# A change to a kernel

A Trainium2 kernel in raw Bass. Each change is traced through the code before it is run; then its result is given, and at the end why.

## The inputs

From the reference program:

~~~python
D_MODEL = 1024
BATCH = 1
SEQ = 512
DEPTH = 1
CTX_LEN = 256
GRID_W = 64
FOURIER_W = 512
FOURIER_GROUPS = 8
RWKV_W = D_MODEL - FOURIER_W
HEAD = 64
N_HEADS = RWKV_W // HEAD
N_DIR = 2
DECAY_RANK = 64
ICLR_RANK = 64
GATE_RANK = 128
D_FF = 2816
RWKV_PROJ_W = 3 * RWKV_W + N_DIR * DECAY_RANK + N_DIR * ICLR_RANK + GATE_RANK
PROJ_W = FOURIER_W + RWKV_PROJ_W
NORM_EPS = 1e-6
GN_EPS = 64e-5
KK_EPS = 1e-12
N_HEADS_2 = 8
HEAD_DIM = 64
D_ATT = N_HEADS_2 * HEAD_DIM
WIN_ROWS_MAX = 8
WIN_COLS = 16
D_CONV = 512
CONV_WIDTH = 31
N_GROUPS = 4
EXPERTS_PER_GROUP = 8
N_EXPERTS = N_GROUPS * EXPERTS_PER_GROUP
TOP_K_IN_GROUP = 2
D_EXPERT = 512
MOE_BLOCK = 128
NEG_INF = -1e30
Q0 = 0
K0 = Q0 + D_ATT
V0 = K0 + D_ATT
GLU0 = V0 + D_ATT
GA0 = GLU0 + 2 * D_CONV
GB0 = GA0 + D_MODEL
D_IN = GB0 + D_MODEL
_drawn_inputs = setup_inputs
def setup_inputs(seed=0):
    out = dict(first_inputs(seed))
    for name, value in second_inputs(seed + 1).items():
        if name != "x":
            out[name + "_2"] = value
    return out
def setup_inputs(seed=0):
    import zlib
    import numpy as np
    out = dict(_drawn_inputs(seed))
    spreads = {}
    factors = {'ctx': 3.136,
     'c_ctx': 5.579,
     'norm1_g': 2.714,
     'norm2_g': 3.098,
     'decay_w2': 8.0,
     'iclr_a2': 5.759,
     'k_k': 8.0,
     'k_a': 5.389,
     'gn_g': 8.0,
     'gn_b': 8.0,
     'fourier_g': 4.579,
     'ffn_conv_b': 6.745,
     'ctx_2': 3.907,
     'b_mod_2': 6.845,
     'norm_mix_2': 8.0,
     'rpb_2': 8.0,
     'conv_b_2': 8.0,
     'conv_ln_g_2': 8.0,
     'conv_ln_b_2': 8.0,
     'norm_ffn_2': 4.977,
     'b_router_group_2': 8.0,
     'b_router_expert_2': 8.0,
     'final_norm_2': 2.832}
    for name, (base, spread) in spreads.items():
        noise = np.random.default_rng([zlib.crc32(name.encode()), seed]).standard_normal(out[name].shape)
        drawn = base * np.exp(spread * noise) if base else spread * noise
        out[name] = jnp.asarray(drawn.astype(out[name].dtype))
    for name, factor in factors.items():
        out[name] = (out[name] * factor).astype(out[name].dtype)
    return out
~~~

## The kernel

This version passes the check below. Parts that the changes do not touch are left out, as marked.

~~~python
import numpy as np
import concourse.bass as bass
import concourse.mybir as mybir
from concourse.alu_op_type import AluOpType as ALU
ACT = mybir.ActivationFunctionType
F32 = mybir.dt.float32
I32 = mybir.dt.int32
U32 = mybir.dt.uint32
AX = mybir.AxisListType.X
ADD, SUB, MUL, MAX = ALU.add, ALU.subtract, ALU.mult, ALU.max
P = 128
D, KD = 1024, 8
SEQ, CTX = 512, 256
ALL = CTX + SEQ
GRID_W, ROWS = 64, SEQ // 64
CH, KC = 512, 4
HEAD = 64
CHUNK = 64
N_CTX, N_CHUNK = CTX // CHUNK, ALL // CHUNK
D_FF = 2816
# ... lines 21 to 28 stand in the diff
RING, SLOT = 4, 2048
def columns(fields):
    at, out = 0, {}
    for name, n in fields:
# ... lines 33 to 57 left out
def shape_constants():
# ... lines 59 to 65 left out
    c[:, CAT["causal"]:][:, :256] = causal.reshape(P, 256)
# ... lines 67 to 69 left out
    c[:, CAT["chunk_start"]:][:, :ALL] = (np.arange(ALL) % CHUNK != 0)[None]
    c[:, CAT["before"]:][:, :128] = p[:, None] < p[None]
    start = np.clip(t * 0 + p[:, None] % 64 - 8, 0, GRID_W - 16)
    inside = (t >= start) & (t < start + 16)
    c[:, CAT["pair_mask"]:][:, :64] = inside[:, ::-1]
    c[:, CAT["pair_neg"]:][:, :64] = np.where(inside, 0, NEG)[:, ::-1]
    c[:, CAT["expert_id"]:][:, :32] = np.arange(32)[None]
# ... lines 77 to 85 stand in the diff
    return np.stack([2 * tok + i % 2, tok], 2).astype(np.int32).reshape(P, 16)
def fourier_constants():
    t = np.arange(SEQ)
    ang = 2 * np.pi * (np.outer(t, t) % SEQ) / SEQ
    seq = np.stack([np.cos(ang), -np.sin(ang)]) / np.sqrt(SEQ)
    j = np.arange(64)
    a64 = 2 * np.pi * (np.outer(j, j) % 64) / 64
    chan = np.zeros((P, 2, P))
# ... lines 94 to 145 left out
        "w_o": tiled(one["w_o_2"][0], 256),
        "w_router": tiled(np.concatenate([one["w_router_group_2"][0], one["w_router_expert_2"][0]], 1), 36)[0],
# ... lines 148 to 152 left out
class Core:
    def __init__(self, nc, d, out):
        self.nc, self.d, self.out = nc, d, out
        self.mem = nc.alloc_sbuf_tensor("mem", [P, 53100], F32)
        self.bank = [nc.alloc_psum_tensor(f"bank{i}", [P, 512], F32) for i in range(8)]
        self.vec = self.mem[:, 0:N_COL]
        self.const = self.mem[:, N_COL:N_COL + N_CONST]
        at = N_COL + N_CONST
# ... lines 161 to 164 left out
        self.silu = [self.mem[:, at + 16 * b:at + 16 * b + 16] for b in range(2)]
        at += 32
        self.ring_at = at
# ... lines 168 to 170 left out
        self.free_at = at
        self.w_loaded = [nc.alloc_semaphore(f"weights_loaded_{i}") for i in range(RING)]
        self.freed = {}
        self.stream = []
# ... lines 175 to 178 left out
    def sem(self, name):
        s = self.named.pop(name, None) or self.nc.alloc_semaphore(name)
        self.live.append(s)
        return s
# ... lines 183 to 189 left out
    def c(self, name, i=0, n=128):
        return self.const[:, CAT[name] + i:CAT[name] + i + n]
    def at(self, words, n):
        assert self.free_at + words + n <= 53100, (self.free_at + words + n)
        return self.mem[:, self.free_at + words:self.free_at + words + n]
    def slot(self, g, n=SLOT):
# ... lines 196 to 202 left out
    def number(self, name, tile):
        return self.place[name, tile]
    def frees(self, numbers, sem, per=1):
# ... lines 206 to 210 left out
    def send_weights(self, sp, upto=None):
        while self.sent < (len(self.stream) if upto is None else upto):
# ... lines 213 to 218 left out
            src = self.stream[g]
            sp.dma_start(self.slot(g, src.shape[1]), src).then_inc(self.w_loaded[g % RING], 16)
            self.sent += 1
def load_stage(k):
    nc, landed = k.nc, k.sem("parameters_landed")
# ... lines 224 to 234 left out
    for kt in range(KD):
# ... lines 236 to 246 left out
def mod_slot_by_product(k, pool, name, g, silu, acc, tmp, t, step, count):
# ... lines 248 to 252 left out
    tmp = tmp.rearrange("p (k m) -> p k m", k=KD)
    c = silu[:, t:2 * KD:2].rearrange("p (k m) -> p k m", m=1).broadcast_to([P, KD, 256])
    pool.tensor_tensor(tmp, w, c, MUL).then_inc(step[0], 1)
    for half in (4, 2, 1):
# ... lines 257 to 264 left out
        last = pe.matmul(bank[0:16, :], k.c("pick", 15 - j, 16), x, start=j == 0, stop=j == len(pieces) - 1)
# ... lines 266 to 268 left out
        last = pe.matmul(bank[:, 16 * q:16 * q + 16], rows[0:16, P * q:P * q + P], k.c("ident", 0, 16)[0:16],
                         start=True, stop=True)
# ... lines 271 to 286 left out
def mod_first_stage(k, x_load):
# ... lines 288 to 290 left out
    tmp, rows = k.at(12288, 2048), k.at(14336, 512)
# ... lines 292 to 298 left out
    with nc.Block("mod_first") as block:
# ... lines 300 to 316 left out
        def _(pe):
            for i in range(4):
                pe.wait_ge(dve_acc, dve_jobs.index((2 * i + 1, 1)) + 1)
                pe.wait_ge(pool_acc, pool_jobs.index((2 * i, 1)) + 1)
# ... lines 321 to 325 left out
            mod_turn(k, pe, k.bank[1], rows).then_inc(turned, 1)
        @block.vector
        def _(dve):
# ... lines 329 to 332 left out
            value = mod_add_bias(k, dve, k.bank[1], 0, 0, 0, 0, 4, added, 0)
            mod_add_bias(k, dve, k.bank[1], 0, 0, 1, 4, 4, added, value)
def norm_stage(k, name, src, dst, parts, gain, shift, work, tiles=KD, first=None, loads=None, mod2=None, experts=None):
    nc = k.nc
    landed = k.sem(name + "_landed") if loads else None
    if mod2:
        pieces, rows = mod2
        mod_summed, mod_rows, mod_turned, mod_added = (k.sem("mod2_" + n) for n in ("summed", "rows", "turned", "added"))
    width = parts[-1][0] + parts[-1][1]
    squares = k.at(work, 2 * width).rearrange("p (n w) -> p n w", n=2)
    rstd = k.at(work + 2 * width, width)
    gains = k.small[:, 0:2 * tiles].rearrange("p (k n) -> p k n", n=2)
    sq, used, rt, rs, scaled, gained, shifted = (k.sem(f"{name}_{s}") for s in (
        "square_ready", "square_used", "root_ready", "rstd_ready", "scaled", "gain_ready", "shifted"))
    with nc.Block(name) as block:
        @block.sync
        def _(sp):
            for to, src_dram in loads or ():
# ... lines 351 to 358 stand in the diff
        def _(act):
            if first is not None:
                act.wait_ge(*first)
            for kt in range(tiles):
                if kt >= 2:
                    act.wait_ge(used, kt - 1)
                act.activation(squares[:, kt % 2], src[:, kt], ACT.Square).then_inc(sq, 1)
            act.wait_ge(used, tiles)
            for a, n, b in parts:
                act.activation(rstd[:, a:a + n], k.bank[b][:, 0:n], ACT.Sqrt, bias=k.v("eps_norm"),
                               scale=1.0 / (tiles * P)).then_inc(rt, 1)
            if mod2:
                act.wait_ge(mod_summed, 1)
                act.activation(rows[0:16], k.bank[2][0:16, :], ACT.Copy).then_inc(mod_rows, 1)
            if shift:
                for kt in range(tiles):
                    for i, (a, n, b) in enumerate(parts):
                        act.wait_ge(scaled, kt * len(parts) + i + 1)
                        act.activation(dst[:, kt, a:a + n], dst[:, kt, a:a + n], ACT.Identity,
                                       bias=shift(kt, i)).then_inc(shifted, 1)
        @block.tensor
        def _(pe):
# ... lines 381 to 386 left out
            if mod2:
                mod_contract(k, pe, k.bank[2], pieces).then_inc(mod_summed, 1)
                pe.wait_ge(mod_rows, 1)
                mod_turn(k, pe, k.bank[3], rows).then_inc(mod_turned, 1)
        @block.vector
        def _(dve):
# ... lines 393 to 408 left out
            if mod2:
                dve.wait_ge(mod_turned, 1)
                value = mod_add_bias(k, dve, k.bank[3], 1, 0, 0, 0, 12, mod_added, 0)
                mod_add_bias(k, dve, k.bank[3], 1, 0, 1, 12, 4, mod_added, value)
def in_proj_stage(k, h, u, pad_rkv, convs, acc):
# ... lines 414 to 419 left out
    rows = acc[:, 4096:4608]
# ... lines 421 to 486 left out
def key_stage(k, kf, kk_out, wd, ad, lora, sig, a, scratch, store, lora_load):
    nc = k.nc
    sq, summed, rt, rs, kraw, kk, stored, landed = (k.sem("key_" + s) for s in (
# ... lines 490 to 636 left out
def scan_stage(k, A, R, K, B, vf, Y, chunk_decay, work):
    nc = k.nc
    off = [work]
    def buf(n=1):
        off[0] += 512 * n
        x = k.at(off[0] - 512 * n, 512 * n)
        return x.rearrange("p (n c) -> p n c", n=n)
# ... lines 644 to 659 left out
    block_of = lambda q, h: slice(64 * (2 * q + h), 64 * (2 * q + h) + 64)
# ... lines 661 to 672 left out
    with nc.Block("scan") as block:
# ... lines 674 to 845 left out
        def _(dve):
# ... lines 847 to 862 left out
            for it in range(N_CHUNK + 1):
# ... lines 864 to 885 left out
                if solve and j >= N_CTX:
                    dve.wait_ge(s["y_mm"], with_r(j + 1))
                    for d in range(2):
# ... lines 889 to 891 left out
                        first = j < N_CTX + (N_CHUNK - N_CTX) // 2
# ... lines 893 to 956 left out
                dve.tensor_tensor(rw[:, ct], Y[:, ct], k.bank[ct][:, :], MUL).then_inc(s["done"], 1)
# ... lines 958 to 983 left out
class Residual:
    def __init__(self, k, name, per, tiles_of, rhs, gate, x, dst, banks=(0, 1, 2, 3), mod=None, rhs_ready=None):
        self.k, self.per, self.tiles_of, self.rhs, self.gate, self.x, self.dst = k, per, tiles_of, rhs, gate, x, dst
        self.banks, self.mod, self.rhs_ready = [k.bank[b] for b in banks], mod, rhs_ready
        self.summed, self.done = k.sem(name + "_summed"), k.sem(name + "_done")
# ... lines 989 to 992 left out
    def products(self, pe):
        k = self.k
        for m in range(KD):
            if m >= 4:
                pe.wait_ge(self.done, m - 3)
# ... lines 998 to 1010 left out
    def additions(self, dve):
        k, mod = self.k, self.mod
        for m in range(KD):
            dve.wait_ge(self.summed, self.per * (m + 1))
            dve.scalar_tensor_tensor(out=self.dst[:, m], in0=self.banks[m % 4][:, :], scalar=self.gate(m), in1=self.x[:, m],
                                     op0=MUL, op1=ADD).then_inc(self.done, 1)
# ... lines 1017 to 1029 stand in the diff
        @block.vector
        def _(dve):
            r.additions(dve)
def halves(k, name):
    def pieces(m):
        g = k.number(name, m // 2)
        w = k.slot(g).rearrange("p (k m) -> p k m", k=KD)
        return [(g, [(w[:, kt, P * (m % 2):P * (m % 2) + P], kt) for kt in range(KD)])]
    return pieces
def ffn_stage(k, h, hidden, work, down_args, mod):
    nc = k.nc
    NP = 3
# ... lines 1042 to 1044 left out
    s = {n: k.sem("ffn_" + n) for n in ("zeroed", "up_mm", "padded", "tap", "tapped", "silu", "hidden")}
    k.frees([k.number("w_up", m) for m in range(KF)], s["up_mm"])
    k.frees_later([k.number("w_down", g) for g in range(16)], "w_down_summed", 1)
    down = Residual(k, "w_down", 2, *down_args, banks=(6, 7, 0, 1), mod=mod, rhs_ready=s["hidden"])
    flat = lambda x: x.rearrange("p r c -> p (r c)")
    with nc.Block("ffn_up") as block:
# ... lines 1051 to 1054 left out
        def _(pool):
            pool.memset(k.at(work, NP * 2 * PADW), 0.0).then_inc(s["zeroed"], 1)
# ... lines 1057 to 1087 left out
        def _(dve):
# ... lines 1089 to 1092 left out
            for m in range(KF):
                dve.wait_ge(s["padded"], m + 1)
                for i in range(9):
                    for h2 in range(2):
                        t = m + KF * h2
                        a = acc[:, m % 2, h2]
                        src = pad[:, m % NP, h2, i // 3:i // 3 + ROWS, i % 3:i % 3 + GRID_W]
# ... lines 1100 to 1110 left out
def block_one(k):
# ... lines 1112 to 1118 left out
    norm_stage(k, "norm1", x0, h, [(0, CTX, 0), (CTX, SEQ, 1)],
               gain=lambda i: [(m1[:, 8:16, 1 - i], k.v("norm1_g", 0, 8))],
               shift=lambda kt, i: m1[:, kt, 1 - i:2 - i], work=12288, first=(x_landed, 16))
# ... lines 1122 to 1134 left out
    zeros = [rp[:, :, 0:SEQ + 2:SEQ + 1]] + [p[:, :, a:b] for p in (kp, vp) for a, b in ((0, 1), (CTX + 1, CTX + 3), (771, 772))]
# ... lines 1136 to 1152 left out
    landed = k.sem("mix_loads_landed")
    loads = [(g2, d["gate_g2"]), (k.at(4096, 2048), d["seq_dft"][0]), (k.at(6144, 2048), d["seq_dft"][1]),
# ... lines 1155 to 1164 left out
    norm_stage(k, "norm2", x1, h2, [(0, SEQ, 0)], gain=lambda i: [(m1[:, 32:40, 0], k.v("norm2_g", 0, 8))],
               shift=lambda kt, i: m1[:, 24 + kt, 0:1], work=0)
# ... lines 1167 to 1169 left out
    def down(m):
        out = []
        for half in range(2):
            g = k.number("w_down", 2 * m + half)
            w = k.slot(g, 11 * P).rearrange("p (k m) -> p k m", k=11)
            out.append((g, [(w[:, i], 11 * half + i) for i in range(11)]))
        return out
    ffn_stage(k, h2, hidden, 11264, (down, hidden, lambda m: m1[:, 40 + m, 0:1], x1, x2), mod_sums)
    src = three(0, KD, ALL)
# ... lines 1179 to 1192 left out
    for i, (g, _, _) in enumerate(units):
# ... lines 1194 to 1298 left out
def attention_stage(k, q, kf, v_tok, att, work_bias, work_s, work_p):
    nc = k.nc
    NB = 3
    NS = 14
# ... lines 1303 to 1308 left out
    landed = [k.sem(f"att_bias_landed_{i}") for i in range(2)]
# ... lines 1310 to 1435 left out
def merge_stage(k, att, conv, gate_a, gate_b, mix):
    nc = k.nc
    s = {n: k.sem("merge_" + n) for n in ("summed", "a", "b", "mix")}
# ... lines 1439 to 1441 left out
    with nc.Block("merge") as block:
# ... lines 1443 to 1446 left out
        def _(pe):
            for m in range(KD):
# ... lines 1449 to 1454 left out
                for n, rhs in enumerate((att, conv)):
                    w = k.slot(ga + n).rearrange("p (k m) -> p k m", k=4)
# ... lines 1457 to 1461 left out
        def _(dve):
            for m in range(KD):
                dve.wait_ge(s["summed"], m + 1)
                dve.tensor_tensor(gate_a[:, m], gate_a[:, m], k.bank[2 * (m % 4)][:, :], MUL).then_inc(s["a"], 1)
                dve.tensor_tensor(gate_b[:, m], gate_b[:, m], k.bank[2 * (m % 4) + 1][:, :], MUL).then_inc(s["b"], 1)
# ... lines 1467 to 1473 stand in the diff
        n = int(np.prod(dims))
        off[0] += n
        x = k.at(off[0] - n, n)
        if len(dims) == 2:
            return x.rearrange("p (a b) -> p a b", a=dims[0])
        if len(dims) == 3:
            return x.rearrange("p (a b c) -> p a b c", a=dims[0], b=dims[1])
        return x
    L, tie, one_g, ex, pg = buf(4, 36), buf(4, 8), buf(4, 4), buf(4, 4), buf(4, 1)
    top = [buf(4, 1), buf(4, 1)]
    gmax, least, total = buf(4, 1), buf(4, 1), buf(4, 1)
# ... lines 1485 to 1511 stand in the diff
        @block.tensor
        def _(pe):
            for tt in range(4):
                for kt in range(KD):
                    last = pe.matmul(k.bank[0][:, 36 * tt:36 * tt + 36], h[:, kt, P * tt:P * tt + P],
                                     w_router[:, kt], start=kt == 0, stop=kt == KD - 1)
            last.then_inc(s["logits"], 1)
            for tt in range(4):
                if tt:
                    pe.wait_ge(s["rows"], tt)
# ... lines 1522 to 1525 left out
            pe.wait_ge(s["rank_in"], 1)
# ... lines 1527 to 1532 left out
            last.then_inc(s["rank"], 1)
        @block.scalar
        def _(act):
            for tt in range(4):
# ... lines 1537 to 1539 left out
                act.activation(tok_rows[:, tt % 2, 0:512], k.bank[2][:, :], ACT.Copy)
                act.activation(tok_rows[:, tt % 2, 512:1024], k.bank[3][:, :], ACT.Copy).then_inc(s["rows"], 1)
            act.wait_ge(s["step"], route_steps["group_shifted"])
            act.activation(ex, ex, ACT.Exp).then_inc(s["exped"], 1)
            act.wait_ge(s["step"], route_steps["pair_shifted"])
# ... lines 1545 to 1551 stand in the diff
                                        ids[:, i], None).then_inc(s["scattered"], 16)
        @block.vector
        def _(dve):
            def step(ins):
                n_step[0] += 1
                ins.then_inc(s["step"], 1)
                dve.wait_ge(s["step"], n_step[0])
            def over(x, n):
                return x.broadcast_to([P, 4, n])
# ... lines 1561 to 1568 left out
            dve.wait_ge(s["logits"], 1)
# ... lines 1570 to 1574 left out
            logits = L[:, :, 4:36].rearrange("p a (g e) -> p a g e", g=4)
# ... lines 1576 to 1586 left out
            for i in range(2):
                for tt in range(4):
                    g = one_g[:, tt, :].rearrange("p (g e) -> p g e", e=1).broadcast_to([P, 4, 8])
                    e = one_e[i][:, tt, :].rearrange("p (g e) -> p g e", g=1).broadcast_to([P, 4, 8])
                    step(dve.tensor_tensor(X[i][:, tt].rearrange("p (g e) -> p g e", g=4), g, e, MUL))
            dve.tensor_tensor(M, X[0], X[1], ADD).then_inc(s["rank_in"], 1)
            dve.wait_ge(s["exped"], 2)
            step(dve.tensor_reduce(total, ex, AX, ADD))
            step(dve.reciprocal(pg, total))
            step(dve.tensor_scalar(total, top[1], 1.0, None, ADD))
            step(dve.reciprocal(total, total))
            step(dve.tensor_tensor(total, total, pg, MUL))
# ... lines 1599 to 1613 stand in the diff
            step(dve.tensor_tensor(tmp, j_tile, flat, ADD))
# ... lines 1615 to 1866 stand in the diff
    s = {n: k.sem("combine_" + n) for n in ("first", "both", "turned", "done")}
    landed = [k.sem(f"combine_landed_{tt}") for tt in range(4)]
    with nc.Block("combine") as block:
        @block.sync
        def _(sp):
            for tt in range(4):
                src = y_dram[2 * P * tt:2 * P * (tt + 1)].rearrange("(p c) w -> p (c w)", c=2)
                sp.dma_start(yr[:, tt].rearrange("p c w -> p (c w)"), src).then_inc(landed[tt], 16)
        @block.vector
        def _(dve):
            for tt in range(4):
                dve.wait_ge(landed[tt], 16)
                dve.tensor_scalar(yr[:, tt, 0], yr[:, tt, 0], weights[:, tt, 0:1], None, MUL).then_inc(s["first"], 1)
                dve.wait_ge(s["first"], tt + 1)
                dve.scalar_tensor_tensor(out=yr[:, tt, 0], in0=yr[:, tt, 1], scalar=weights[:, tt, 1:2], in1=yr[:, tt, 0],
                                         op0=MUL, op1=ADD).then_inc(s["both"], 1)
            for kt in range(KD):
                dve.wait_ge(s["turned"], kt + 1)
                dve.scalar_tensor_tensor(out=x[:, kt], in0=k.bank[kt % 4][:, :], scalar=gate(kt), in1=x[:, kt],
                                         op0=MUL, op1=ADD).then_inc(s["done"], 1)
        @block.tensor
        def _(pe):
            pe.wait_ge(s["both"], 4)
            for kt in range(KD):
                if kt >= 4:
                    pe.wait_ge(s["done"], kt - 3)
# ... lines 1893 to 1895 left out
def block_two(k, src):
# ... lines 1897 to 1900 left out
    m2 = k.mod[1]
    hm = three(6144, KD, ALL)
    norm_stage(k, "norm_mix", src, hm, [(0, CTX, 0), (CTX, SEQ, 1)],
               gain=lambda i: [(m2[:, 8:16, 1 - i], k.v("norm_mix", 0, 8))],
               shift=lambda kt, i: m2[:, kt, 1 - i:2 - i], work=18432)
# ... lines 1906 to 1910 left out
    att = three(32896, 4, SEQ)
    attention_stage(k, q, kf, v_tok, att, 6144, 7936, 34944)
    mix = three(34944, 8, SEQ)
# ... lines 1914 to 1937 stand in the diff
    return out
def order_of_use(k):
    for g in range(8):
        k.put("ada1", g)
    order = [*range(8, 16), *range(4, 8), 16, 17, 18, *range(4)]
    for i, m in enumerate(order):
# ... lines 1944 to 1967 left out
def build(nc, d, out, only_first=False):
# ... lines 1969 to 1974 left out
    stored = k.sem("result_stored")
# ... lines 1976 to 1991 left out
~~~

## The check

Each version is built for the chip and then run in the instruction-level simulator with its race detector on. The run must end, and the outputs must be finite and agree with the reference within bounds. A version can fail by a data race, a semaphore race, a deadlock, NaN or inf, wrong values, a read of memory that it has not written, or a refusal by the build. The simulator fills memory that was never written with NaN and refuses most reads of bytes that still belong to an earlier tile.

## Change 1, to the kernel above

~~~diff
--- before.py
+++ after.py
@@ -21,8 +21,11 @@
 KF = D_FF // P
 N_EXP, N_GRP, PER_GRP, D_EXP = 32, 4, 8, 512
 N_PAIR = SEQ * 2
-OVER = 7
-N_BLK = N_EXP + OVER
+SUBROWS = 64
+OVER = 15
+N_TURN = N_EXP // 2
+OVER_TURNS = (OVER + 1) // 2
+N_COLS = N_TURN + OVER_TURNS
 DECAY_SCALE = -float(np.exp(-0.5))
 NEG = -1e30
 MOD_BESIDE = [range(0, 3), range(3, 6), range(6, 10), range(10, 14), range(14, 18), range(18, 21), range(21, 24), ()]
@@ -77,9 +80,9 @@
     c[:, CAT["pick"] + 15] = 1
     return c
 def blank_table():
-    t = np.zeros((P, N_BLK, 2), np.int32)
-    t[:, :, 0] = N_PAIR + np.arange(P * N_BLK).reshape(P, N_BLK)
-    return t.reshape(P, -1)
+    t = np.zeros((N_COLS * P, 2), np.int32)
+    t[:, 0] = N_PAIR + np.arange(N_COLS * P)
+    return t.reshape(16, -1)
 def row_ids():
     p, i = np.arange(P)[:, None], np.arange(8)[None]
     tok = p + P * (i // 2)
@@ -351,8 +354,7 @@
                 sp.dma_start(to, src_dram).then_inc(landed, 16)
             k.send_weights(sp)
             if experts:
-                experts.send_gate_up(sp, 0, 0)
-                experts.send_down(sp, 0, 0)
+                experts.send(sp, 6, 9)
             if loads:
                 sp.wait_ge(landed, 16 * len(loads))
         @block.scalar
@@ -1017,13 +1019,15 @@
             for g in MOD_BESIDE[m] if mod else ():
                 for t in range(2 if g < 8 else 1):
                     mod_slot(k, dve, "ada2", g, k.silu[1], mod[t][:, 256 * g:256 * g + 256], t, self.mod_step, self.mod_acc)
-def residual_stage(k, name, *args):
+def residual_stage(k, name, *args, experts=None):
     nc = k.nc
     r = Residual(k, name, *args)
     with nc.Block(name) as block:
         @block.sync
         def _(sp):
             k.send_weights(sp)
+            if experts:
+                experts.send(sp, 0, 6)
         @block.tensor
         def _(pe):
             r.products(pe)
@@ -1467,7 +1471,7 @@
                 dve.wait_ge(s["a"], m + 1)
                 dve.wait_ge(s["b"], m + 1)
                 dve.tensor_tensor(mix[:, m], gate_a[:, m], gate_b[:, m], ADD).then_inc(s["mix"], 1)
-def route_stage(k, h, weights, table, h_dram, table_dram, w_router, ids, work, experts):
+def route_stage(k, h, weights, table, h_dram, table_dram, w_router, ids, work, at_rows):
     nc = k.nc
     off = [work]
     def buf(*dims):
@@ -1485,27 +1489,28 @@
     picked, masked, part = buf(4, 8), buf(4, 8), buf(4, 4, 8)
     one_e = [buf(4, 8), buf(4, 8)]
     X = [buf(4, 32), buf(4, 32)]
-    M, dest, tmp = buf(4, 32), buf(4, 32), buf(4, 32)
-    j_tile, count, extra, upto = buf(4, 32), buf(32), buf(32), buf(32)
+    M, tmp = buf(4, 32), buf(4, 32)
+    rank, rank_j, upto = buf(160), buf(160), buf(32)
+    per = lambda x: x[:, 0:128].rearrange("p (a n) -> p a n", a=4)
+    dest, j_tile, count, extra = per(rank), per(rank_j), rank[:, 128:160], rank_j[:, 128:160]
+    late = k.at(at_rows + 2 * D, (OVER + 1) * 32).rearrange("p (o n) -> p o n", o=OVER + 1)
     slot_f = buf(4, 2)
     slot_i = buf(4, 2).bitcast(I32)
-    tok_rows = k.at(work + 2048, 2 * D).rearrange("p (n w) -> p n w", n=2)
-    s = {n: k.sem("route_" + n) for n in ("logits", "step", "exped", "rank_in", "rank", "slots", "blank", "scattered",
+    tok_rows = k.at(at_rows, 2 * D).rearrange("p (n w) -> p n w", n=2)
+    s = {n: k.sem("route_" + n) for n in ("logits", "step", "exped", "rank_in", "rank", "slots", "scattered",
                                          "loaded", "turned", "rows")}
+    by_turn = table_dram.rearrange("(b p) t -> p b t", p=P)
     rows_out = [k.sem(f"route_rows_out_{i}") for i in range(2)]
     iota = k.c("expert_id", 0, 32)
     n_step = [0]
     with nc.Block("route") as block:
         @block.sync
         def _(sp):
-            sp.dma_start(table_dram.rearrange("(p b) t -> p (b t)", p=P), k.blank).then_inc(s["blank"], 16)
-            experts.send_gate_up(sp, 1, 1)
-            experts.send_down(sp, 1, 1)
             for tt in range(4):
                 sp.wait_ge(s["rows"], tt + 1)
                 sp.dma_start(h_dram[P * tt:P * tt + P], tok_rows[:, tt % 2]).then_inc(rows_out[tt % 2], 16)
             sp.wait_ge(s["scattered"], 128)
-            sp.dma_start(table, table_dram.rearrange("(p b) t -> p (b t)", p=P)).then_inc(s["loaded"], 16)
+            sp.dma_start(table, by_turn).then_inc(s["loaded"], 16)
             sp.wait_ge(s["loaded"], 16)
             for out in rows_out:
                 sp.wait_ge(out, 32)
@@ -1545,7 +1550,6 @@
             act.activation(top[1], top[1], ACT.Exp).then_inc(s["exped"], 1)
         @block.gpsimd
         def _(pool):
-            pool.wait_ge(s["blank"], 16)
             pool.wait_ge(s["slots"], 1)
             for i in range(8):
                 pool.indirect_dma_start(table_dram, bass.IndirectOffsetOnAxis(slot_i[:, i // 2, i % 2:i % 2 + 1].bitcast(U32), 0),
@@ -1599,15 +1603,13 @@
             step(dve.tensor_copy(weights[:, :, 0:1], total))
             step(dve.tensor_tensor(weights[:, :, 1:2], total, top[1], MUL))
             dve.wait_ge(s["rank"], 1)
-            step(dve.tensor_copy(dest, k.bank[1][:, 0:128].rearrange("p (a n) -> p a n", a=4)))
-            step(dve.tensor_copy(count, k.bank[1][:, 128:160]))
-            step(dve.tensor_scalar(j_tile, dest, 128.0, None, ALU.is_ge))
-            step(dve.tensor_scalar(extra, count, 128.0, None, ALU.is_gt))
-            for t in (256.0, 384.0):
-                step(dve.scalar_tensor_tensor(out=j_tile, in0=dest, scalar=t, in1=j_tile, op0=ALU.is_ge, op1=ADD))
-                step(dve.scalar_tensor_tensor(out=extra, in0=count, scalar=t, in1=extra, op0=ALU.is_gt, op1=ADD))
+            step(dve.tensor_copy(rank[:, 0:128], k.bank[1][:, 0:128]))
+            step(dve.tensor_scalar(count, k.bank[1][:, 128:160], 0.5, None, SUB))
+            step(dve.tensor_scalar(rank_j, rank, float(SUBROWS), None, ALU.is_ge))
+            for t in range(2, SEQ // SUBROWS):
+                step(dve.scalar_tensor_tensor(out=rank_j, in0=rank, scalar=float(SUBROWS * t), in1=rank_j, op0=ALU.is_ge, op1=ADD))
             step(dve.tensor_tensor_scan(upto, k.c("ones", 0, 32), extra, 0.0, MUL, ADD))
-            step(dve.scalar_tensor_tensor(out=dest, in0=j_tile, scalar=-128.0, in1=dest, op0=MUL, op1=ADD))
+            step(dve.scalar_tensor_tensor(out=dest, in0=j_tile, scalar=-float(SUBROWS), in1=dest, op0=MUL, op1=ADD))
             step(dve.tensor_tensor(count, upto, extra, SUB))
             step(dve.scalar_tensor_tensor(out=count, in0=count, scalar=31.0, in1=iota, op0=ADD, op1=SUB))
             flat = count.rearrange("p (a n) -> p a n", a=1).broadcast_to([P, 4, 32])
@@ -1615,252 +1617,220 @@
             step(dve.scalar_tensor_tensor(out=tmp, in0=j_tile, scalar=0.5, in1=tmp, op0=ALU.is_gt, op1=MUL))
             ids4 = iota.rearrange("p (a n) -> p a n", a=1).broadcast_to([P, 4, 32])
             step(dve.tensor_tensor(tmp, tmp, ids4, ADD))
-            step(dve.scalar_tensor_tensor(out=dest, in0=dest, scalar=float(N_BLK), in1=tmp, op0=MUL, op1=ADD))
+            step(dve.scalar_tensor_tensor(out=dest, in0=tmp, scalar=float(SUBROWS), in1=dest, op0=MUL, op1=ADD))
             for i in range(2):
                 step(dve.tensor_tensor(tmp, X[i], dest, MUL))
                 step(dve.tensor_reduce(slot_f[:, :, i:i + 1], tmp, AX, ADD))
-            for i in range(OVER):
-                step(dve.tensor_scalar(tmp[:, 0], upto, float(i), None, ALU.is_le))
-                step(dve.tensor_reduce(k.over_f[:, i:i + 1], tmp[:, 0], AX, ADD))
-            step(dve.tensor_copy(k.over_f[:, OVER:OVER + 1], upto[:, 31:32]))
+            dve.tensor_copy(slot_i, slot_f).then_inc(s["slots"], 1)
+            which = iota[:, 0:OVER + 1].rearrange("p (o n) -> p o n", n=1).broadcast_to([P, OVER + 1, 32])
+            each = upto.rearrange("p (o n) -> p o n", o=1).broadcast_to([P, OVER + 1, 32])
+            step(dve.tensor_tensor(late, each, which, ALU.is_le))
+            step(dve.tensor_reduce(k.over_f[:, 0:OVER + 1], late, AX, ADD))
+            step(dve.tensor_scalar(k.over_f[:, 0:OVER + 1], k.over_f[:, 0:OVER + 1], float(N_EXP - 1), None, ALU.min))
+            step(dve.tensor_copy(k.over_f[:, OVER + 1:OVER + 2], upto[:, 31:32]))
             step(dve.tensor_copy(k.over_i, k.over_f))
-            dve.tensor_copy(slot_i, slot_f).then_inc(s["slots"], 1)
 route_steps = {"group_shifted": 7, "pair_shifted": 26}
 class Experts:
+    SLOTS = 9
     def __init__(self, k, at):
-        self.d = k.d
-        self.gate_w, self.up_w, self.down_w = (
-            [k.at(at + 4096 * (2 * i + h), 4096).rearrange("p (k n) -> p k n", k=kt) for h in range(2)]
-            for i, kt in enumerate((KD, KD, 4)))
-        self.gate_up_landed = [k.sem(f"moe_gate_up_landed_{i}") for i in range(2)]
-        self.down_landed = [k.sem(f"moe_down_landed_{i}") for i in range(2)]
-    def load(self, sp, name, e, to, landed):
+        self.k, self.d = k, k.d
+        self.slots = [k.at(at + 4096 * i, 4096) for i in range(7)] + [
+            k.mem[:, k.ring_at + 4096 * i:k.ring_at + 4096 * (i + 1)] for i in range(2)]
+        self.landed = [k.sem(f"moe_weights_landed_{i}") for i in range(self.SLOTS)]
+        self.gate_mm, self.up_mm, self.down_mm = k.sem("moe_gate_mm"), k.sem("moe_up_mm"), k.sem("moe_down_mm")
+        self.stream = []
+        for n in range(N_TURN + 1):
+            if n < N_TURN:
+                self.stream += [(name, n, h) for name in ("w_gate", "w_upe") for h in range(2)]
+            if n:
+                self.stream += [("w_downe", n - 1, h) for h in range(2)]
+        self.number = {m: i for i, m in enumerate(self.stream)}
+        self.uses = [len(range(i, len(self.stream), self.SLOTS)) for i in range(self.SLOTS)]
+    def view(self, slot, name):
+        return self.slots[slot].rearrange("p (k n) -> p k n", k=4 if name == "w_downe" else KD)
+    def weights(self, name, n, h):
+        if n < N_TURN:
+            i = self.number[name, n, h]
+            return self.view(i % self.SLOTS, name), self.landed[i % self.SLOTS], 16 * (i // self.SLOTS + 1)
+        slot = 2 * ("w_gate", "w_upe", "w_downe").index(name) + h
+        return self.view(slot, name), self.landed[slot], 16 * (self.uses[slot] + n - N_TURN + 1)
+    def load(self, sp, name, e, slot):
         src = self.d[name][bass.ds(e, 1)].rearrange("a p n -> (a p) n")
-        sp.dma_start(to.rearrange("p k n -> p (k n)"), src).then_inc(landed, 16)
-    def send_gate_up(self, sp, e, h):
-        self.load(sp, "w_gate", e, self.gate_w[h], self.gate_up_landed[h])
-        self.load(sp, "w_upe", e, self.up_w[h], self.gate_up_landed[h])
-    def send_down(self, sp, e, h):
-        self.load(sp, "w_downe", e, self.down_w[h], self.down_landed[h])
-def moe_stage(k, experts, table, h_dram, y_dram, at):
+        sp.dma_start(self.slots[slot], src).then_inc(self.landed[slot], 16)
+    def send(self, sp, first, end):
+        for i in range(first, end):
+            name, n, h = self.stream[i]
+            if i >= self.SLOTS:
+                before, m, _ = self.stream[i - self.SLOTS]
+                done = {"w_gate": self.gate_mm, "w_upe": self.up_mm, "w_downe": self.down_mm}[before]
+                sp.wait_ge(done, m + 1)
+            self.load(sp, name, 2 * n + h, i % self.SLOTS)
+def moe_stage(k, experts, table, h_dram, y_dram, at_rows, at_work):
     nc = k.nc
-    def buf(n, *shape):
-        at[0] += n
-        return k.mem[:, at[0] - n:at[0]]
-    gate_w, up_w, down_w = experts.gate_w, experts.up_w, experts.down_w
-    gu_landed, down_landed = experts.gate_up_landed, experts.down_landed
-    rows = [buf(D) for _ in range(2)]
-    y = [buf(D) for _ in range(2)]
-    x = buf(D).rearrange("p (k n) -> p k n", k=KD)
-    act_g, hid, hid_t = buf(D_EXP), buf(D_EXP), buf(D_EXP).rearrange("p (k n) -> p k n", k=4)
-    token, row = [buf(1).bitcast(I32) for _ in range(2)], [buf(1).bitcast(I32) for _ in range(2)]
-    s = {n: k.sem("moe_" + n) for n in ("token", "row", "x_turned", "x", "gate_mm", "up_mm", "silu", "hid", "h_turned", "hid_t",
-                                       "down_mm", "y")}
+    rows = [k.at(at_rows + D * i, D) for i in range(2)]
+    y = [k.at(at_rows + 2 * D + D * i, D) for i in range(2)]
+    x = k.at(at_work, D).rearrange("p (k n) -> p k n", k=KD)
+    act_g, hid = k.at(at_work + D, D_EXP), k.at(at_work + D + D_EXP, D_EXP)
+    hid_t = k.at(at_work + D + 2 * D_EXP, D_EXP).rearrange("p (k n) -> p k n", k=4)
+    s = {n: k.sem("moe_" + n) for n in ("x_turned", "x", "silu", "hid", "h_turned", "hid_t", "y")}
+    gate_mm, up_mm, down_mm = experts.gate_mm, experts.up_mm, experts.down_mm
     gathered = [k.sem(f"moe_gathered_{i}") for i in range(2)]
     stored = [k.sem(f"moe_stored_{i}") for i in range(2)]
     n_ready = k.sem("moe_count_ready")
-    turns = k.sem("moe_pool_turns")
-    def send_gate_up(sp, e, n, h):
-        sp.wait_ge(s["up_mm"], n - 1)
-        experts.send_gate_up(sp, e, h)
-    def send_down(sp, e, n, h):
-        sp.wait_ge(s["down_mm"], n - 1)
-        experts.send_down(sp, e, h)
-    def gather(pool, n, h, first):
-        if not first:
+    halves = (slice(0, SUBROWS), slice(SUBROWS, P))
+    def gather(pool, n):
+        if n >= 2:
             pool.wait_ge(s["x_turned"], n - 1)
-            pool.sem_inc(turns, 1)
-        pool.tensor_copy(token[h].rearrange("p (a t) -> p a t", a=1), table[:, bass.ds(n, 1), 1:2]).then_inc(s["token"], 1)
-        pool.wait_ge(s["token"], n + 1)
-        pool.sem_inc(turns, 1)
-        pool.indirect_dma_start(rows[h], None, h_dram,
-                                bass.IndirectOffsetOnAxis(token[h].bitcast(U32), 0)).then_inc(gathered[h], 16)
-    def scatter(pool, n, i, h, first):
-        if not first:
-            pool.wait_ge(stored[h], 16 * i)
-            pool.sem_inc(turns, 1)
-        pool.tensor_copy(row[h].rearrange("p (a t) -> p a t", a=1), table[:, bass.ds(n, 1), 0:1]).then_inc(s["row"], 1)
-        pool.wait_ge(s["row"], n + 1)
+        pool.indirect_dma_start(rows[n % 2], None, h_dram,
+                                bass.IndirectOffsetOnAxis(table[:, n, 1:2].bitcast(U32), 0)).then_inc(gathered[n % 2], 16)
+    def scatter(pool, n):
         pool.wait_ge(s["y"], n + 1)
-        pool.sem_inc(turns, 1)
-        pool.indirect_dma_start(y_dram, bass.IndirectOffsetOnAxis(row[h].bitcast(U32), 0), y[h], None,
-                                bounds_check=N_PAIR - 1, oob_is_err=False).then_inc(stored[h], 16)
-    def turn_x(pe, n, i, h, first):
-        pe.wait_ge(gathered[h], 16 * (i + 1))
-        if not first:
+        pool.indirect_dma_start(y_dram, bass.IndirectOffsetOnAxis(table[:, n, 0:1].bitcast(U32), 0), y[n % 2], None,
+                                bounds_check=N_PAIR - 1, oob_is_err=False).then_inc(stored[n % 2], 16)
+    def turn_x(pe, n):
+        pe.wait_ge(gathered[n % 2], 16 * (n // 2 + 1))
+        if n:
             pe.wait_ge(s["x"], n)
         for kt in range(KD):
-            last = pe.transpose(k.bank[kt // 4][:, P * (kt % 4):P * (kt % 4) + P], rows[h][:, kt:D:KD], k.c("ident"))
+            last = pe.transpose(k.bank[kt // 4][:, P * (kt % 4):P * (kt % 4) + P], rows[n % 2][:, kt:D:KD], k.c("ident"))
         last.then_inc(s["x_turned"], 1)
-    def gate_up(pe, n, i, h, first):
+    def both_experts(pe, bank, name, n, xs, tiles, cols=slice(0, 512)):
+        pair = [experts.weights(name, n, h) for h in range(2)]
+        for _, landed, value in pair:
+            pe.wait_ge(landed, value)
+        for kt in range(tiles):
+            for h in range(2):
+                last = pe.matmul(bank[halves[h], :], xs[:, kt, halves[h]], pair[h][0][:, kt, cols],
+                                 start=kt == 0, stop=kt == tiles - 1, skip_group_check=True)
+        return last
+    def gate_up(pe, n):
         pe.wait_ge(s["x"], n + 1)
-        pe.wait_ge(gu_landed[h], 32 * (i + 1))
-        if not first:
+        if n:
+            pe.wait_ge(s["silu"], n)
+        both_experts(pe, k.bank[2], "w_gate", n, x, KD).then_inc(gate_mm, 1)
+        if n:
             pe.wait_ge(s["hid"], n)
-        for kt in range(KD):
-            last = pe.matmul(k.bank[2][:, :], x[:, kt], gate_w[h][:, kt], start=kt == 0, stop=kt == KD - 1)
-        last.then_inc(s["gate_mm"], 1)
-        for kt in range(KD):
-            last = pe.matmul(k.bank[3][:, :], x[:, kt], up_w[h][:, kt], start=kt == 0, stop=kt == KD - 1)
-        last.then_inc(s["up_mm"], 1)
+        both_experts(pe, k.bank[3], "w_upe", n, x, KD).then_inc(up_mm, 1)
     def turn_hidden(pe, n):
         pe.wait_ge(s["hid"], n + 1)
+        if n:
+            pe.wait_ge(s["hid_t"], n)
         for kt in range(4):
             last = pe.transpose(k.bank[4][:, P * kt:P * kt + P], hid[:, kt:D_EXP:4], k.c("ident"))
         last.then_inc(s["h_turned"], 1)
-    def down(pe, n, i, h, first):
+    def down(pe, n):
         pe.wait_ge(s["hid_t"], n + 1)
-        pe.wait_ge(down_landed[h], 16 * (i + 1))
-        if not first:
+        if n:
             pe.wait_ge(s["y"], n)
         for half in range(2):
-            for kt in range(4):
-                last = pe.matmul(k.bank[5 + half][:, :], hid_t[:, kt], down_w[h][:, kt, 512 * half:512 * half + 512],
-                                 start=kt == 0, stop=kt == 3)
-        last.then_inc(s["down_mm"], 1)
-    def act_part(act, n, first):
+            last = both_experts(pe, k.bank[5 + half], "w_downe", n, hid_t, 4, slice(512 * half, 512 * half + 512))
+        last.then_inc(down_mm, 1)
+    def act_part(act, n):
         act.wait_ge(s["x_turned"], n + 1)
-        if not first:
-            act.wait_ge(s["up_mm"], n)
+        if n:
+            act.wait_ge(up_mm, n)
         act.activation(x[:, 0:4].rearrange("p k n -> p (k n)"), k.bank[0][:, :], ACT.Copy)
         act.activation(x[:, 4:8].rearrange("p k n -> p (k n)"), k.bank[1][:, :], ACT.Copy).then_inc(s["x"], 1)
-    def act_silu(act, n, first):
-        act.wait_ge(s["gate_mm"], n + 1)
-        if not first:
+    def act_silu(act, n):
+        act.wait_ge(gate_mm, n + 1)
+        if n:
             act.wait_ge(s["hid"], n)
         act.activation(act_g, k.bank[2][:, :], ACT.Silu).then_inc(s["silu"], 1)
-    def dve_hidden(dve, n, first):
+    def dve_hidden(dve, n):
         dve.wait_ge(s["silu"], n + 1)
-        dve.wait_ge(s["up_mm"], n + 1)
-        if not first:
+        dve.wait_ge(up_mm, n + 1)
+        if n:
             dve.wait_ge(s["h_turned"], n)
         dve.tensor_tensor(hid, act_g, k.bank[3][:, :], MUL).then_inc(s["hid"], 1)
-    def dve_turned(dve, n, first):
+    def dve_turned(dve, n):
         dve.wait_ge(s["h_turned"], n + 1)
-        if not first:
-            dve.wait_ge(s["down_mm"], n)
+        if n:
+            dve.wait_ge(down_mm, n)
         dve.tensor_copy(hid_t.rearrange("p k n -> p (k n)"), k.bank[4][:, :]).then_inc(s["hid_t"], 1)
-    def dve_rows(dve, n, i, h, first_half):
-        dve.wait_ge(s["down_mm"], n + 1)
-        if not first_half:
-            dve.wait_ge(stored[h], 16 * i)
-        dve.tensor_copy(y[h][:, 0:512], k.bank[5][:, :])
-        dve.tensor_copy(y[h][:, 512:1024], k.bank[6][:, :]).then_inc(s["y"], 1)
-    def over_blocks(eng, run):
+    def dve_rows(dve, n):
+        dve.wait_ge(down_mm, n + 1)
+        if n >= 2:
+            dve.wait_ge(stored[n % 2], 16 * (n // 2))
+        dve.tensor_copy(y[n % 2][:, 0:512], k.bank[5][:, :])
+        dve.tensor_copy(y[n % 2][:, 512:1024], k.bank[6][:, :]).then_inc(s["y"], 1)
+    def over_turns(eng, run):
         eng.wait_ge(n_ready, 1)
-        for o in range(OVER):
-            count = eng.value_load(k.over_i[0:1, OVER:OVER + 1], min_val=0, max_val=OVER)
-            with eng.If(count > o):
+        for o in range(OVER_TURNS):
+            count = eng.value_load(k.over_i[0:1, OVER + 1:OVER + 2], min_val=0, max_val=OVER)
+            with eng.If(count > 2 * o):
                 run(o)
-    LAST = N_EXP - 1
     with nc.Block("moe") as block:
         @block.sync
         def _(sp):
-            send_gate_up(sp, 2, 2, 0)
-            with sp.Fori(1, N_EXP // 2 - 1) as i:
+            experts.send(sp, experts.SLOTS, len(experts.stream))
+            def over(o):
+                n = N_TURN + o
+                sp.wait_ge(down_mm, n)
                 for h in range(2):
-                    n = 2 * i + 1 + h
-                    send_gate_up(sp, n, n, 1 - h)
-                    send_down(sp, n - 1, n - 1, h)
-            send_gate_up(sp, LAST, LAST, 1)
-            send_down(sp, LAST - 1, LAST - 1, 0)
-            send_down(sp, LAST, LAST, 1)
-            def over(o):
-                n = N_EXP + o
-                e = sp.value_load(k.over_i[0:1, o:o + 1], min_val=0, max_val=N_EXP - 1)
-                send_gate_up(sp, e, n, n % 2)
-                send_down(sp, e, n, n % 2)
-            over_blocks(sp, over)
+                    e = sp.value_load(k.over_i[0:1, 2 * o + h:2 * o + h + 1], min_val=0, max_val=N_EXP - 1)
+                    for i, name in enumerate(("w_gate", "w_upe", "w_downe")):
+                        experts.load(sp, name, e, 2 * i + h)
+            over_turns(sp, over)
         @block.gpsimd
         def _(pool):
             pool.sem_inc(n_ready, 1)
-            gather(pool, 0, 0, True)
-            gather(pool, 1, 1, True)
-            for n in range(2, 4):
-                gather(pool, n, n % 2, False)
-                scatter(pool, n - 2, 0, n % 2, True)
-            with pool.Fori(2, N_EXP // 2) as i:
-                for h in range(2):
-                    gather(pool, 2 * i + h, h, False)
-                    scatter(pool, 2 * i + h - 2, i - 1, h, False)
-            scatter(pool, LAST - 1, N_EXP // 2 - 1, 0, False)
-            scatter(pool, LAST, N_EXP // 2 - 1, 1, False)
+            gather(pool, 0)
+            gather(pool, 1)
+            for n in range(N_TURN):
+                if n + 2 < N_TURN:
+                    gather(pool, n + 2)
+                scatter(pool, n)
             def over(o):
-                n = N_EXP + o
-                gather(pool, n, n % 2, False)
-                scatter(pool, n, n // 2, n % 2, False)
-            over_blocks(pool, over)
-            pool.wait_ge(stored[0], 8 * N_EXP)
-            pool.wait_ge(stored[1], 8 * N_EXP)
-            for o in range(OVER):
-                count = pool.value_load(k.over_i[0:1, OVER:OVER + 1], min_val=0, max_val=OVER)
-                with pool.If(count > o):
-                    pool.wait_ge(stored[o % 2], 8 * N_EXP + 16 * (o // 2 + 1))
+                gather(pool, N_TURN + o)
+                scatter(pool, N_TURN + o)
+            over_turns(pool, over)
+            for h in range(2):
+                pool.wait_ge(stored[h], 8 * N_TURN)
+            for o in range(OVER_TURNS):
+                count = pool.value_load(k.over_i[0:1, OVER + 1:OVER + 2], min_val=0, max_val=OVER)
+                with pool.If(count > 2 * o):
+                    pool.wait_ge(stored[o % 2], 8 * N_TURN + 16 * (o // 2 + 1))
         @block.tensor
         def _(pe):
-            def block_of(n, i, h, first=False, i_before=None, i_next=None):
-                gate_up(pe, n, i, h, first)
-                if i_next is not None:
-                    turn_x(pe, n + 1, i_next, 1 - h, False)
-                if i_before is not None:
-                    down(pe, n - 1, i_before, 1 - h, False)
+            turn_x(pe, 0)
+            for n in range(N_TURN):
+                gate_up(pe, n)
+                if n + 1 < N_TURN:
+                    turn_x(pe, n + 1)
+                if n:
+                    down(pe, n - 1)
                 turn_hidden(pe, n)
-            turn_x(pe, 0, 0, 0, True)
-            block_of(0, 0, 0, first=True, i_next=0)
-            gate_up(pe, 1, 0, 1, False)
-            turn_x(pe, 2, 1, 0, False)
-            down(pe, 0, 0, 0, True)
-            turn_hidden(pe, 1)
-            with pe.Fori(1, N_EXP // 2 - 1) as i:
-                block_of(2 * i, i, 0, i_before=i - 1, i_next=i)
-                block_of(2 * i + 1, i, 1, i_before=i, i_next=i + 1)
-            i = N_EXP // 2 - 1
-            block_of(LAST - 1, i, 0, i_before=i - 1, i_next=i)
-            block_of(LAST, i, 1, i_before=i)
-            down(pe, LAST, i, 1, False)
+            down(pe, N_TURN - 1)
             def over(o):
-                n = N_EXP + o
-                turn_x(pe, n, n // 2, n % 2, False)
-                block_of(n, n // 2, n % 2)
-                down(pe, n, n // 2, n % 2, False)
-            over_blocks(pe, over)
+                n = N_TURN + o
+                turn_x(pe, n)
+                gate_up(pe, n)
+                turn_hidden(pe, n)
+                down(pe, n)
+            over_turns(pe, over)
         @block.scalar
         def _(act):
-            act_part(act, 0, True)
-            act_silu(act, 0, True)
-            with act.Fori(1, N_EXP) as n:
-                act_part(act, n, False)
-                act_silu(act, n, False)
+            for n in range(N_TURN):
+                act_part(act, n)
+                act_silu(act, n)
             def over(o):
-                act_part(act, N_EXP + o, False)
-                act_silu(act, N_EXP + o, False)
-            over_blocks(act, over)
+                act_part(act, N_TURN + o)
+                act_silu(act, N_TURN + o)
+            over_turns(act, over)
         @block.vector
         def _(dve):
-            dve_hidden(dve, 0, True)
-            dve_turned(dve, 0, True)
-            dve_hidden(dve, 1, False)
-            dve_rows(dve, 0, 0, 0, True)
-            dve_turned(dve, 1, False)
-            dve_hidden(dve, 2, False)
-            dve_rows(dve, 1, 0, 1, True)
-            dve_turned(dve, 2, False)
-            with dve.Fori(1, N_EXP // 2 - 1) as i:
-                for h in range(2):
-                    n = 2 * i + 1 + h
-                    dve_hidden(dve, n, False)
-                    dve_rows(dve, n - 1, i, h, False)
-                    dve_turned(dve, n, False)
-            dve_hidden(dve, LAST, False)
-            dve_rows(dve, LAST - 1, N_EXP // 2 - 1, 0, False)
-            dve_turned(dve, LAST, False)
-            dve_rows(dve, LAST, N_EXP // 2 - 1, 1, False)
+            for n in range(N_TURN):
+                dve_hidden(dve, n)
+                if n:
+                    dve_rows(dve, n - 1)
+                dve_turned(dve, n)
+            dve_rows(dve, N_TURN - 1)
             def over(o):
-                n = N_EXP + o
-                dve_hidden(dve, n, False)
-                dve_turned(dve, n, False)
-                dve_rows(dve, n, n // 2, n % 2, False)
-            over_blocks(dve, over)
+                n = N_TURN + o
+                dve_hidden(dve, n)
+                dve_turned(dve, n)
+                dve_rows(dve, n)
+            over_turns(dve, over)
 def combine_stage(k, y_dram, weights, x, gate, at):
     nc = k.nc
     yr = k.at(at, 8192).rearrange("p (t c w) -> p t c w", t=4, c=2)
@@ -1914,24 +1884,24 @@
     x4 = three(6144, KD, SEQ)
     merge_stage(k, att, conv, ga, gb, mix)
     k.frees_later([k.number("w_o", g) for g in range(4)], "w_o_summed", 2)
-    residual_stage(k, "w_o", 1, halves(k, "w_o"), mix, lambda m: m2[:, 16 + m, 0:1], x, x4)
     k.retire()
+    experts = Experts(k, 10240)
+    residual_stage(k, "w_o", 1, halves(k, "w_o"), mix, lambda m: m2[:, 16 + m, 0:1], x, x4, experts=experts)
     h, x = three(0, KD, SEQ), x4
-    experts = Experts(k, 10240)
     w_router = three(4096, KD, 36)
-    table = k.at(4384, 2 * N_BLK).bitcast(I32).rearrange("p (b t) -> p b t", t=2)
-    k.blank = k.at(4464, 2 * N_BLK).bitcast(I32)
-    ids = k.at(4544, 16).bitcast(I32).rearrange("p (i t) -> p i t", t=2)
-    weights = k.at(4560, 8).rearrange("p (t c) -> p t c", t=4)
-    k.over_f, k.over_i = k.at(4568, 8), k.at(4576, 8).bitcast(I32)
+    table = k.at(4384, 2 * N_COLS).bitcast(I32).rearrange("p (b t) -> p b t", t=2)
+    ids = k.at(4432, 16).bitcast(I32).rearrange("p (i t) -> p i t", t=2)
+    weights = k.at(4448, 8).rearrange("p (t c) -> p t c", t=4)
+    k.over_f, k.over_i = k.at(4456, OVER + 2), k.at(4476, OVER + 2).bitcast(I32)
     h_dram = nc.dram_tensor("h_rows", [SEQ, D], F32, kind="Internal").ap()
     y_dram = nc.dram_tensor("y_rows", [N_PAIR, D], F32, kind="Internal").ap()
-    table_dram = nc.dram_tensor("slot_table", [P * N_BLK, 2], I32, kind="Internal").ap()
+    table_dram = nc.dram_tensor("slot_table", [P * N_COLS, 2], I32, kind="Internal").ap()
     norm_stage(k, "norm_ffn", x, h, [(0, SEQ, 0)], gain=lambda i: [(m2[:, 32:40, 0], k.v("norm_ffn", 0, 8))],
-               shift=lambda kt, i: m2[:, 24 + kt, 0:1], work=34816, experts=experts,
-               loads=[(k.at(4096, 288), d["w_router"]), (k.blank, d["blank"]), (k.at(4544, 16).bitcast(I32), d["ids"])])
-    route_stage(k, h, weights, table, h_dram, table_dram, w_router, ids, 34816, experts)
-    moe_stage(k, experts, table, h_dram, y_dram, [k.free_at + 10240 + 6 * 4096])
+               shift=lambda kt, i: m2[:, 24 + kt, 0:1], work=38912, experts=experts,
+               loads=[(k.at(4096, 288), d["w_router"]), (k.at(4432, 16).bitcast(I32), d["ids"]),
+                      (table_dram.rearrange("(a b) t -> a (b t)", a=16), d["blank"])])
+    route_stage(k, h, weights, table, h_dram, table_dram, w_router, ids, 4500, 38912)
+    moe_stage(k, experts, table, h_dram, y_dram, 0, 38912)
     combine_stage(k, y_dram, weights, x, lambda m: m2[:, 40 + m, 0:1], 10240)
     out = three(0, KD, SEQ)
     norm_stage(k, "final2", x, out, [(0, SEQ, 0)], gain=lambda i: [(k.v("final_norm", 0, 8), None)], shift=None, work=10240)
~~~

### Trace

1. The diff, hunk by hunk.
   - Constants: 64-row sub-blocks, OVER 15, N_TURN 16, OVER_TURNS 8, N_COLS 24.
   - `blank_table` becomes [16, 384].
   - `norm_stage` sends stream items 6..8. `residual_stage` sends 0..5.
   - `route_stage`: new `rank`/`rank_j`/`late` buffers, table order `(b p)`, `blank` semaphore removed, `slots` raised earlier.
   - `Experts`: nine slots, seven at 10240 and two over the weight ring.
   - `moe_stage`: unrolled, two experts per turn, banks 2, 3, 5, 6 shared by partition halves.
   - `block_two`: `k.retire()` moved, addresses renumbered.

2. Table arithmetic. `rank_j` counts the thresholds 64..448 that are reached. Counts enter as count-0.5, so count 64 gives 0 extra, 65 gives 1 and 512 gives 7. For j>0, `tmp` becomes 31 + (upto-extra) + j, so the first overflow block is 32. The slot is 64*block + rank - 64*j. Block b sits in column b//2, half b%2, which `"(b p) t -> p b t"` delivers. Regular turn n loads `2 * n + h`, the same pairing.

3. Is OVER=15 enough? There are 1024 pairs and no expert holds more than 512. Fifteen extra blocks over n used experts need at least 960+n pairs. Sixteen would need 1024+n, which is impossible. With an odd count, the second half of the last turn has `over_f` 32, clipped to 31. Its table rows are blank: token 0, and a destination of at least 1024 dropped by `bounds_check`. No row goes wrong.

4. `late` is [P,16,32], written by `each is_le which` and then reduced to 16 values. Entry 16 receives `upto[:, 31:32]`. `over_i` copies 17 words, all written. The [P,16] output holds the reduction's 16 results. The earlier forms kept a size-1 dimension; the Trainium skill does not state the builder's shape rule, so a small doubt remains.

5. SBUF. Table 4384..4432, ids ..4448, weights ..4456, `over_f` ..4473, `over_i` 4476..4493. Route buffers from 4500: 232 words through total, then 64, 128, 64, 256, 256, 320, 32 and 16, in all 1368, ending at 5868. x4 starts at 6144, so nothing overlaps. The upper end is 38912+2560=41472 words; the old moe buffers ended at 41476. That is below the extent already used.

6. Does the early weight load hit live data? Slots 0..5 are 10240..34816. The w_o block reads `mix` at 34944..39040 and writes x4 at 6144..10240. The `x` operand is bound in left-out lines. Attention and merge operands were consumed before this block. Slot 6 (34816..38912) overlaps `mix`, but item 6 is sent only in norm_ffn. Slots 7 and 8 lie on the ring and are also sent there, after the w_o products. norm_ffn work is 38912..40448, above slot 6.

7. Does moving `k.retire()` lose a semaphore in use? `k.sem` pops `w_o_summed` from `named`, so the name survives outside `live` until Residual is built, if retire treats only `live`. The body of retire is left out. The merge semaphores belong to a finished block. Those of Experts are still made after retire.

8. Blank table. `table_dram.rearrange("(a b) t -> a (b t)", a=16)` is [16,384], matching the source. The third load raises `landed` to 48, and SP waits for 48 before norm_ffn ends. The scatters come in the next block, so the removed `blank` wait is covered. The reload waits for `scattered` 128.

9. Weight stream: g0,g0,u0,u0,g1,g1,u1,u1,d0,d0,g2... up to d15, 96 items. PE consumes gate0, up0, gate1, up1, down0, gate2, the same order.
   - Item 9 (down0, h=1) uses slot 0 after `gate_mm`≥1, and PE waits 32 there.
   - Item 50 uses slot 5 and replaces item 41.
   - Item 95 uses slot 5 and waits 16*11.
   - In overflow, slots 0..5 each had 11 uses, so turn 16 waits 192, and SP first waits `down_mm`≥16.
   Each load follows the PE wait on its predecessor, so one semaphore never has two loads in flight.

10. Could the halves of a bank clear each other? Both groups set `start` at kt 0 in one bank, on partitions 0..63 and 64..127. The Trainium skill's PSUM page puts the zero region at bank × quadrants written, so groups in different quadrants are independent. The TensorE page takes the column tile from the output start; 64 is allowed. Both operands span all 128 rows, so no row tiles differ.

11. Banks between engines. Gate n waits `silu`≥n, after ACT has read bank 2. Up n waits `hid`≥n, after DVE has read bank 3. Transposes into bank 4 wait `hid_t`≥n, and down waits `y`≥n for banks 5 and 6. Banks 0 and 1 are guarded by `x`≥n. At n=1, ACT overwrites x only after `up_mm`≥1. The splitting of the old `hid` wait leaves no bank open.

12. Gather and scatter. Gather 2 waits `x_turned`≥1, so rows[0] has been read. Middle trip n=8: gather(10) waits 9, scatter(8) waits `y`≥9, and DVE rows(8) waited `stored[0]`≥64, four scatters. At n=15, `stored[1]`≥112 covers 1..13. The removed Pool wait on `stored` protected the `row` copy, and offsets now come straight from `table`, constant in this block. Scatter n+2 still follows `stored` through DVE's wait and `y`.

13. Is there a cycle? PE does turn_x(n+1) before down(n-1). Pool issues gather(n+1) before scatter(n-1). DVE does hidden(n), rows(n-1), turned(n), while PE does down(n-1) before turn_hidden(n). Every wait points back. The final waits are 8*16=128 per parity, plus 16 per overflow turn.

14. moe's rows and y occupy 0..4096, the old h. Route waits for both `rows_out` at 32 before its end, and the router products are done by then. Table and weights begin above 4096 and survive until combine.

15. Builder limits: SP now makes 8 count loads and 16 expert loads, against 7 and 7. Whether registers are released is not stated by the Trainium skill. Semaphores after retire number below the 256 on the core, of which some are reserved.

16. Weighing. The riskiest new accesses are the w_o-time loads into 10240..34816, closed by `mix` starting at 34944 and x4 ending at 10240, and the shared-bank groups, closed by the quadrant rule. Residual doubt lies in left-out retire, the source of `x` and builder register use. No failure follows from the printed lines; a pass is forecast.

Verdict before the run: it passes the check (chance of passing: 80 in 100).

### Result

The version passed the check. It also gave the right result on a Trainium2 chip.

## Why change 1 passed

A near version deadlocked:

~~~text
DeadlockException: Deadlock detected!
simulate(): machine quiescent with 7 timeline(s) still parked — deadlock:
  Core 0: PL waits for DVE, DVE waits for PE, PE waits for PL.
  The program has branches, so an instruction said to be still to come may never run.
  Core 0: PL is stuck at I-13743 (RegisterMove, just before kernel.py:1688): moe_y (Sem143) is 0 and must be >= 1. DVE I-16377 (TensorCopy, kernel.py:1755) would add 1, but comes 1 instruction after I-16376, where DVE is stuck; 23 more instructions would add to it.
[cut]
~~~

From that version to this one:

~~~diff
--- before.py
+++ after.py
@@ -1778,7 +1778,7 @@
             gather(pool, 1)
             for n in range(N_TURN):
-                scatter(pool, n)
                 if n + 2 < N_TURN:
                     gather(pool, n + 2)
+                scatter(pool, n)
             def over(o):
                 gather(pool, N_TURN + o)
~~~

The order of gather and scatter on Pool is a place that could have broken, as the near version shows. PE runs `gate_up(pe, 1)`, then `turn_x(pe, 2)`, then `down(pe, 0)`. `turn_x(pe, 2)` waits for `gathered[0]` at 16*(2//2+1) = 32, which needs gather(2).

The passing loop issues `gather(pool, n + 2)` before `scatter(pool, n)`. At n=0, gather(2) needs only `x_turned` ≥ 1, which `turn_x(pe, 0)` gives. Scatter(0) may then wait for `s["y"]` ≥ 1 without holding PE back.

The near version swaps those two lines, and the message matches: Pool is stuck with `moe_y` at 0 and needing 1. DVE is stuck one instruction before the TensorCopy that would add it, likely in `dve_rows(dve, 0)` on `dve.wait_ge(down_mm, n + 1)`. PE waits for Pool, likely at `turn_x(pe, 2)`, with `down(pe, 0)` behind it. Gather(2) sits behind scatter(0), so the cycle closes.

The rule is that a wait holds everything later on the same in-order queue. The loop order comes from the code; the PSUM page of the Trainium skill calls the GpSimdE queue strict FIFO. The chip result is given for the passing version; the near version on a chip is not run.

The trace in hindsight. The forecast was right. Step 13 decided it: it sets `turn_x(n+1)` before `down(n-1)` on PE beside gather(n+1) before scatter(n-1) on Pool, the order the near version breaks. It says "Every wait points back" without following turn 2, where PE needs `gathered[0]` at 32. Step 16 ranks the early loads and the shared banks as riskiest and does not name this order. Steps 6 and 7 rested on left-out lines (where `x` lies, what retire does), steps 4 and 15 on unstated builder rules. The pass settles that the build accepts the reduction's shape and SP's extra loads, and that the simulator met no fault from the early loads or the moved `k.retire()`; the chip run gave the right result.

To carry over. When a queue that both fetches inputs and stores results is rewritten or unrolled, check that each fetch the consumer needs before producing a result is issued ahead of the store that waits for that result.
